# A change to a kernel

A Trainium2 kernel in raw Bass for eight cores. Each change is traced through the code before it is run; then its result is given, and at the end why.

## The inputs

From the reference program:

~~~python
D_MODEL = 1024
BATCH = 16
SEQ = 2048
DEPTH = 1
N_HEADS = 8
N_KV_HEADS = 2
HEAD_DIM = 64
Q_WIDTH = N_HEADS * HEAD_DIM
KV_WIDTH = N_KV_HEADS * HEAD_DIM
ROPE_THETA = 500000.0
ROT_FRACTION = 4
IDX_HEADS = 8
IDX_DIM = 64
IDXQ_WIDTH = IDX_HEADS * IDX_DIM
TOPK_MAX = 256
Q_BLOCK = 128
CONV_DIM = 512
CONV_WIDTH = 3
N_BRANCHES = 2
IN_SPLIT_SIZES = (Q_WIDTH, KV_WIDTH, KV_WIDTH, IDXQ_WIDTH, IDX_DIM, IDX_HEADS,
                  CONV_DIM, CONV_DIM, CONV_DIM, N_BRANCHES * D_MODEL)
IN_WIDTH = Q_WIDTH + 2 * KV_WIDTH + IDXQ_WIDTH + IDX_DIM + IDX_HEADS + 3 * CONV_DIM + N_BRANCHES * D_MODEL
N_GROUPS = 4
EXPERTS_PER_GROUP = 8
N_EXPERTS = N_GROUPS * EXPERTS_PER_GROUP
EXPERT_TOPK = 2
D_EXPERT = 512
EXPERT_BLOCK = 128
LN_EPS = 1e-5
DEEPNORM_ALPHA = (2 * DEPTH) ** 0.25
DEEPNORM_BETA = (8 * DEPTH) ** -0.25
def setup_inputs(seed: int = 0) -> dict:
    key = jax.random.key(seed)
    ks = jax.random.split(key, 20)
    nrm = jax.random.normal
    L = DEPTH
    v_lo = Q_WIDTH + KV_WIDTH
    v_hi = v_lo + KV_WIDTH
    w_in = nrm(ks[1], (L, D_MODEL, IN_WIDTH), jnp.float32) * D_MODEL ** -0.5
    w_in = w_in.at[:, :, v_lo:v_hi].multiply(DEEPNORM_BETA)
    return {
        "x": nrm(ks[0], (BATCH, SEQ, D_MODEL), jnp.float32),
        "w_in": w_in,
        "gate_bias": 0.01 * nrm(ks[2], (L, N_BRANCHES * D_MODEL), jnp.float32),
        "w_attn_up": nrm(ks[3], (L, Q_WIDTH, D_MODEL), jnp.float32) * Q_WIDTH ** -0.5 * DEEPNORM_BETA,
        "w_conv_up": nrm(ks[4], (L, CONV_DIM, D_MODEL), jnp.float32) * CONV_DIM ** -0.5 * DEEPNORM_BETA,
        "conv_w": nrm(ks[5], (L, CONV_WIDTH, CONV_DIM), jnp.float32) * CONV_WIDTH ** -0.5,
        "w_out": nrm(ks[6], (L, D_MODEL, D_MODEL), jnp.float32) * D_MODEL ** -0.5 * DEEPNORM_BETA,
        "ln1_g": 1.0 + 0.02 * nrm(ks[7], (L, D_MODEL), jnp.float32),
        "ln1_b": 0.02 * nrm(ks[8], (L, D_MODEL), jnp.float32),
        "router_group_w": nrm(ks[9], (L, D_MODEL, N_GROUPS), jnp.float32) * D_MODEL ** -0.5,
        "router_group_b": 0.01 * nrm(ks[10], (L, N_GROUPS), jnp.float32),
        "router_expert_w": nrm(ks[11], (L, N_GROUPS, D_MODEL, EXPERTS_PER_GROUP), jnp.float32) * D_MODEL ** -0.5,
        "router_expert_b": 0.01 * nrm(ks[12], (L, N_GROUPS, EXPERTS_PER_GROUP), jnp.float32),
        "w_gate_e": nrm(ks[13], (L, N_EXPERTS, D_MODEL, D_EXPERT), jnp.float32) * D_MODEL ** -0.5,
        "w_up_e": nrm(ks[14], (L, N_EXPERTS, D_MODEL, D_EXPERT), jnp.float32) * D_MODEL ** -0.5,
        "w_down_e": nrm(ks[15], (L, N_EXPERTS, D_EXPERT, D_MODEL), jnp.float32) * D_EXPERT ** -0.5 * DEEPNORM_BETA,
        "ln2_g": 1.0 + 0.02 * nrm(ks[16], (L, D_MODEL), jnp.float32),
        "ln2_b": 0.02 * nrm(ks[17], (L, D_MODEL), jnp.float32),
    }
~~~

## The kernel

This version passes the check below. Parts that the changes do not touch are left out, as marked.

~~~python
import numpy as np
import ml_dtypes
import concourse.bass as bass
import concourse.mybir as mybir
from contextlib import ExitStack
from concourse.bass_utils import run_bass_kernel_spmd
F32 = mybir.dt.float32
BF16 = mybir.dt.bfloat16
I32 = mybir.dt.int32
ALU = mybir.AluOpType
AF = mybir.ActivationFunctionType
AXX = mybir.AxisListType.X
# ... lines 13 to 18 left out
ALPHA = 2.0 ** 0.25
LN_EPS = 1e-5
# ... lines 21 to 27 stand in the diff
    at = [0] * len(parts)
    for _ in range(sum(n for _, n in parts)):
        k = min((k for k in range(len(parts)) if at[k] < parts[k][1]), key=lambda k: ((at[k] + 1) / parts[k][1], k))
        next(parts[k][0])
# ... lines 32 to 48 stand in the diff
        self.n = 0
    def up(self):
        self.n += 1
        return self.sem, 1
class Turn:
    def __init__(self):
        self.n = 0
    def take(self):
        self.n += 1
        return (self.n - 1) % 2
def index_steps(q):
    out = []
    for j in range(4 * (q % 4), 4 * (q % 4) + 4):
        length = 128 * (j + 1)
        for n in range((length + 511) // 512):
            for cp in range(4):
                out.append((j, n, cp, min(512, length - n * 512)))
    return out
def index_base(q):
    return sum(len(index_steps(k)) for k in range(q))
def tile_base(t):
    return index_base(t // 4) + sum(1 for s in index_steps(t // 4) if s[0] < t % NT)
# ... lines 71 to 82 stand in the diff
    return sum(rounds(k) - 1 for k in range(q))
def mask_groups(q):
    out = []
    for jq in range(4):
        j = 4 * (q % 4) + jq
        out += [(jq, g0, min(8, j + 1 - g0)) for g0 in range(0, j + 1, 8)]
    return out
# ... lines 90 to 98 stand in the diff
    EI = "ExternalInput"
    x_d = nc.dram_tensor("x", [2, S, D], F32, kind=EI)
# ... lines 101 to 118 left out
    xT_d = nc.dram_tensor("xT_scr", [8, 128, 8, 512], BF16, kind="Internal")
# ... lines 120 to 129 left out
    def sem(name):
        return nc.alloc_semaphore(name=name)
    whole = ExitStack()
    def sbuf(frame, name, shape, dtype):
        return frame.enter_context(nc.sbuf_tensor("s_" + name, list(shape), dtype))
    def psum(name, cols):
        return whole.enter_context(nc.psum_tensor("p_" + name, [128, cols], F32))
    P01, P23 = psum("P01", 1024), psum("P23", 1024)
    P4, P5, P6, P7 = psum("P4", 512), psum("P5", 512), psum("P6", 512), psum("P7", 512)
    PAB = (P01, P23)
    R = (P4[:, 0:512], P5[:, 0:512], P6[:, 0:512])
    YB = (P4[:, 0:512], P5[:, 0:512], P7[:, 0:512])
    Q = (P01[:, 0:512], P01[:, 512:1024], P23[:, 0:512], P23[:, 512:1024])
    consts = sbuf(whole, "consts", [128, 320], F32)
    ident_b = sbuf(whole, "ident_b", [128, 128], BF16)
# ... lines 145 to 152 left out
    fa = ExitStack()
    wtm = sbuf(fa, "wtm", [128, 8, 1352], BF16)
    cs_sb = sbuf(fa, "cs_sb", [128, 2, NT, 8], F32)
    xst = [sbuf(fa, f"xst{i}", [128, D], F32) for i in range(2)]
    xTt = [sbuf(fa, f"xTt{i}", [128, 8, 128], BF16) for i in range(2)]
    qq = [sbuf(fa, f"qq{i}", [128, 16, 64], BF16) for i in range(2)]
    rotq = [sbuf(fa, f"rotq{i}", [128, 16, 16], F32) for i in range(2)]
    kf = sbuf(fa, "kf", [128, 328], F32)
    kk1 = sbuf(fa, "kkone", [128, 3, 64], BF16)
    kk = [sbuf(fa, f"kk{i}", [128, 3, 2, 64], BF16) for i in range(2)]
    rt = [sbuf(fa, f"rt{i}", [128, 16, 8], F32) for i in range(4)]
    rk = [sbuf(fa, f"rk{i}", [128, 3, 8], F32) for i in range(4)]
    sc = [[sbuf(fa, f"sc{a}_{i}", [128, 128 * (9 + 4 * a + i)], F32) for i in range(4)] for a in range(2)]
# ... lines 166 to 175 stand in the diff
    rec = sbuf(fa, "rec", [128, 2, 4], F32)
    attn_tm = sbuf(fa, "attn_tm", [128, 4, 512], BF16)
    bst = [sbuf(fa, f"bst{i}", [128, 4, 4, 6], F32) for i in range(2)]
    mv = sbuf(fa, "mv", [128, 4, 2], F32)
    sd = sbuf(fa, "sd", [128, 4], F32)
    sa = sbuf(fa, "sa", [128, 2, 4], F32)
    am = sbuf(fa, "am", [128, 4], F32)
    wd = sbuf(fa, "wd", [128, 4], F32)
    lo4 = sbuf(fa, "lo4", [128, 4], F32)
    hs = sbuf(fa, "hs", [128, 16, 2, 4], F32)
    st8 = sbuf(fa, "st8", [128, 2, 4], F32)
    d8 = sbuf(fa, "d8", [128, 2, 4], F32)
    g4 = sbuf(fa, "g4", [128, 4], F32)
    cnt4 = sbuf(fa, "cnt4", [128, 4], F32)
    thr4 = sbuf(fa, "thr4", [128, 4], F32)
# ... lines 191 to 202 left out
    s_xTst = [sem(f"xT_stored{i}") for i in range(2)]
# ... lines 204 to 212 left out
    s_fta = sem("feat_a_copied")
# ... lines 214 to 220 stand in the diff
    s_thr = sem("count_targets_set")
# ... lines 222 to 230 left out
    s_mT = sem("mT_copied")
# ... lines 232 to 234 left out
    s_nrm = sem("attn_normalised")
    s_atr = sem("attn_transposed")
    s_aTc = sem("attnT_copied")
    s_aTst = sem("attnT_stored")
# ... lines 239 to 251 left out
    xTc = [sbuf(fb, f"xTc{i}", [128, 8, 512], BF16) for i in range(2)]
# ... lines 253 to 300 left out
    s_xTc = [sem(f"xT_loaded{i}") for i in range(2)]
# ... lines 302 to 382 left out
    PZ = ((P01[:, 0:512], P01[:, 512:1024]), (P23[:, 0:512], P23[:, 512:1024]), (P4[:, 0:512], P5[:, 0:512]), (P6[:, 0:512], P7[:, 0:512]))
# ... lines 384 to 398 stand in the diff
                u = take()
                P = PAB[u]
                if what == "X":
# ... lines 402 to 404 left out
                    for dc in range(8):
                        i = pe.transpose(P[:, dc * 128:(dc + 1) * 128], xst[t % 2][:, dc * 128:(dc + 1) * 128], ident_f)
                    i.then_inc(s_xtr, 1)
                    emptied[u] = [(s_xTa, t + 1), (s_xTd, t + 1)]
                elif what == "Q":
# ... lines 410 to 424 left out
                else:
# ... lines 426 to 431 left out
                    for c in range(8):
                        pe.transpose(bview(P)[:, c + 4 * (c // 4), :], q2[:, c * 128:(c + 1) * 128], ident_b[:])
                    for c in range(3):
                        i = pe.transpose(bview(P)[:, 12 + c, :], k2[:, c * 128:(c + 1) * 128], ident_b[:])
                    i.then_inc(s_tr2, 1)
                    emptied[u] = [(s_fta, t + 1), (s_ftd, t + 1)]
                yield
        def index(q):
            b = q // 4
            k0 = index_base(q)
            steps = index_steps(q)
            fi, fk = feat_i[q % 2], feat_k[b]
# ... lines 444 to 456 stand in the diff
                if k == 0:
                    pe.wait_ge(s_ftd, 4 * q + 4)
# ... lines 459 to 465 stand in the diff
            sum_heads(len(steps) - 1)
# ... lines 467 to 484 stand in the diff
            e0 = attn_base(q)
            n_s = 4 * c + 4
            fq, fk = feat_a[q % 4], feat_k[b]
            def weigh_values(hp, i):
                E = e0 + hp * n_s + i
# ... lines 490 to 495 stand in the diff
                            ins = pe.matmul(O[:, jj * 65:(jj + 1) * 65], lhsT=ebuf[E % 3][:, hh, jj * 128:(jj + 1) * 128],
                                            rhs=V_aug[b][:, i, hp // 2, :], start=(i == 0 and jj == 0),
                                            stop=(i == 4 * c + jj), skip_group_check=True)
                ins.then_inc(s_pv, 1)
            for hp in range(4):
                kvh = hp // 2
                for i in range(n_s):
                    off = max(0, i - 4 * c) * 128
                    u = take()
                    P = PAB[u]
                    if hp == 0 and i == 0:
                        pe.wait_ge(s_mT, mask_base(q + 1))
# ... lines 508 to 510 left out
                    pe.matmul(P[:, off:512], lhsT=fk[0:64, kvh, i * 128:(i + 1) * 128], rhs=fq[0:64, hp, off:512], start=True, stop=False)
                    pe.matmul(P[:, 512 + off:1024], lhsT=fk[64:128, kvh, i * 128:(i + 1) * 128], rhs=fq[64:128, hp, off:512], start=True, stop=False)
                    pe.matmul(P[:, off:512], lhsT=ident_b[:], rhs=mT[c % 2][:, i, off:512], start=False, stop=True)
                    pe.matmul(P[:, 512 + off:1024], lhsT=ident_b[:], rhs=mT[c % 2][:, i, off:512], start=False, stop=True).then_inc(s_s, 1)
                    emptied[u] = [(s_exp, e0 + hp * n_s + i + 1)]
                    if i > 0:
# ... lines 517 to 531 stand in the diff
                if k == 0:
                    pe.wait_ge(s_xTc[g % 2], 16 * (g // 2 + 1))
                    if g == 0:
                        pe.wait_ge(s_wfm, 48)
                        pe.wait_ge(s_exp, N_ATT)
                        pe.wait_ge(s_nrm, 32)
                        pe.wait_ge(s_aTc, 16)
                for r, col0 in ((0, k * 128), (1, 1024 + k * 128), (2, 512 + k * 128)):
# ... lines 540 to 544 left out
                    for dc in range(8):
                        ins = pe.matmul(Q[u % 4], lhsT=wfm[:, dc, col0:col0 + 128], rhs=xTc[g % 2][:, dc, :], start=(dc == 0), stop=(dc == 7))
# ... lines 547 to 679 left out
        def combine(ti):
# ... lines 681 to 692 left out
            for hf in range(2):
                pe.matmul(PZ[ti % 4][hf], lhsT=dgm[ti % 4][:, 0, :], rhs=Y0[ti % NBF][:, hf * 512:(hf + 1) * 512], start=False, stop=False)
# ... lines 695 to 701 stand in the diff
            for k in range(12):
# ... lines 703 to 713 left out
        for ex in range(NEXP):
# ... lines 715 to 723 left out
    def act_program(act):
        turn = Turn()
        def project(q):
            for what, tt in PROJECT:
                t = 4 * q + tt
                P = PAB[turn.take()]
                if what == "X":
                    act.wait_ge(s_xtr, t + 1)
                    if t >= 2:
                        act.wait_ge(s_projk, t - 1)
                        act.wait_ge(s_xTst[t % 2], 16 * (t // 2))
                    act.activation(out=xTt[t % 2][:, 0:4, :], in_=P[:, 0:512].rearrange("p (c t) -> p c t", t=128), func=AF.Copy).then_inc(s_xTa, 1)
                elif what == "Q":
                    v16 = P[:].rearrange("p (h d) -> p h d", d=64)
                    act.wait_ge(s_projq, t + 1)
                    if t >= 2:
                        act.wait_ge(s_tr2, t - 1)
                        act.wait_ge(s_ropeq, t - 1)
                    act.activation(out=rotq[t % 2][:], in_=v16[:, :, 0:16], func=AF.Copy)
                    act.activation(out=qq[t % 2][:, :, 16:64], in_=v16[:, :, 16:64], func=AF.Copy).then_inc(s_qcp, 1)
                elif what == "K":
                    act.wait_ge(s_projk, t + 1)
                    if t >= 1:
                        act.wait_ge(s_vwi, t)
                        act.wait_ge(s_kdup, t)
                    act.activation(out=kf[:], in_=P[:, 0:328], func=AF.Copy).then_inc(s_kcp, 1)
                else:
                    act.wait_ge(s_tr2, t + 1)
                    if tt == 0 and q >= 4:
                        act.wait_ge(s_aTst, 16 * (q - 3))
                    act.activation(out=feat_a[q % 4][:, :, tt * 128:(tt + 1) * 128], in_=bview(P)[:, 0:4, :], func=AF.Copy).then_inc(s_fta, 1)
                yield
        def index(q):
            k0 = index_base(q)
            steps = index_steps(q)
            def score_copy(k):
                j, n, cp, N = steps[k]
                if cp == 3:
# ... lines 762 to 770 stand in the diff
            score_copy(len(steps) - 1)
            yield
            yield
        def search(q):
            by_act = searched(q)[1]
            act.wait_ge(s_mom, q + 1)
            act.activation(out=sd[:], in_=mv[:, :, 1], func=AF.Sqrt).then_inc(s_sig, 1)
# ... lines 778 to 786 stand in the diff
                            act.wait_ge(s_st_ini, q + 1)
                            if q > 0:
                                act.wait_ge(s_mtr, mask_base(q))
                        else:
                            act.wait_ge(s_st, move_base(q) + it)
                        act.activation(out=mk[jq][:, 0:L], in_=sc[q % 2][jq][:, 0:L], func=AF.Sign, bias=st8[:, 1, jq:jq + 1], scale=1.0,
# ... lines 793 to 798 stand in the diff
                act.wait_ge(s_mtr, m + 1)
                if m == 0:
# ... lines 801 to 807 stand in the diff
        def attn(q):
            c = q % 4
            e0 = attn_base(q)
            n_s = 4 * c + 4
            for hp in range(4):
                for i in range(n_s):
                    P = PAB[turn.take()]
                    E = e0 + hp * n_s + i
                    off = max(0, i - 4 * c) * 128
                    act.wait_ge(s_s, E + 1)
                    if E >= 3:
                        act.wait_ge(s_pv, E - 2)
# ... lines 820 to 830 stand in the diff
                n = 4 * g + k
# ... lines 832 to 834 left out
                act.activation(out=cin2[k % 2][:], in_=Q[(3 * k) % 4], func=AF.Copy).then_inc(s_cin, 1)
# ... lines 836 to 843 left out
            act.activation(out=gA2[dmc % 2][:], in_=Q[0], func=AF.Sigmoid, bias=gb[:, dmc:dmc + 1], scale=1.0).then_inc(s_gA, 1)
# ... lines 845 to 847 left out
            act.activation(out=gC2[dmc % 2][:], in_=Q[1], func=AF.Sigmoid, bias=gb[:, 8 + dmc:9 + dmc], scale=1.0).then_inc(s_gC, 1)
        def back(g, k):
# ... lines 850 to 852 left out
            if 6 <= k < 10:
# ... lines 854 to 858 left out
                act.activation(out=hbf[4 * (g % 2) + jj][:], in_=ys[jj][:], func=AF.Copy).then_inc(s_hbf, 1)
                for hf in range(2):
# ... lines 861 to 864 left out
                    act.activation(out=hT[:, 4 * hf:4 * hf + 4, :], in_=R[v % 3].rearrange("p (c t) -> p c t", t=128), func=AF.Copy).then_inc(s_hT, 1)
# ... lines 866 to 871 left out
        def slots_copy(ex, st):
# ... lines 873 to 876 left out
            act.activation(out=xsT[ex % 2][:, :, st * 128:(st + 1) * 128], in_=bview(P6), func=AF.Copy).then_inc(s_xsT[0], 1)
        def gate(ex, fc):
# ... lines 879 to 882 left out
            act.activation(out=sg[fc % 2][:], in_=PAB[n % 2][:, 0:CAP], func=AF.Silu).then_inc(s_sg, 1)
        def y_copy(ex):
            for st in range(3):
                n = 3 * ex + st
                act.wait_ge(s_dn, 2 * n + 1)
                if n >= 3:
# ... lines 889 to 895 stand in the diff
            for k in range(12):
# ... lines 897 to 906 left out
        for ex in range(NEXP):
# ... lines 908 to 919 left out
    def dve_program(dve):
        step = Count(s_dv)
        turn = Turn()
        def project(q):
            for what, tt in PROJECT:
                t = 4 * q + tt
                P = PAB[turn.take()]
                if what == "X":
                    dve.wait_ge(s_xtr, t + 1)
                    if t >= 2:
                        dve.wait_ge(s_projk, t - 1)
                        dve.wait_ge(s_xTst[t % 2], 16 * (t // 2))
                    dve.tensor_copy(out=xTt[t % 2][:, 4:8, :], in_=P[:, 512:1024].rearrange("p (c t) -> p c t", t=128)).then_inc(s_xTd, 1)
                elif what == "T":
                    dve.wait_ge(s_tr2, t + 1)
                    if tt == 0 and q >= 2:
                        dve.wait_ge(s_qk, index_base(q - 1))
                    tok = slice(tt * 128, (tt + 1) * 128)
                    key = slice((t % NT) * 128, (t % NT + 1) * 128)
                    dve.tensor_copy(out=feat_i[q % 2][:, :, tok], in_=bview(P)[:, 8:12, :])
                    dve.tensor_copy(out=feat_k[q // 4][:, :, key], in_=bview(P)[:, 12:15, :]).then_inc(s_ftd, 1)
                yield
        def index(q):
            k0 = index_base(q)
            steps = index_steps(q)
            def moments(k):
                j, n, cp, N = steps[k]
                w = min(512, 128 * j - 512 * n)
                if cp == 3 and j >= 2 and w > 0:
                    dve.wait_ge(s_sc, (k0 + k) // 4 + 1)
                    dve.bn_stats(out=bst[q % 2][:, j % 4, n, :], in_=sc[q % 2][j % 4][:, n * 512:n * 512 + w]).then_inc(*step.up())
# ... lines 951 to 961 stand in the diff
            moments(len(steps) - 2)
            yield
            moments(len(steps) - 1)
            yield
        def search(q):
            c = q % 4
            by_dve, by_act = searched(q)
            n_it = rounds(q)
            def compare(it):
                dve.wait_ge(s_dv, step.n)
                dve.wait_ge(s_cnt, sign_base(q) + (it + 1) * len(by_act))
# ... lines 973 to 1008 left out
            yield
# ... lines 1010 to 1018 stand in the diff
                            dve.wait_ge(s_st_ini, q + 1)
                            if q > 0:
                                dve.wait_ge(s_mtr, mask_base(q))
                        else:
                            dve.wait_ge(s_st, move_base(q) + it)
                        dve.tensor_scalar(out=mk[jq][:, 0:L], in0=sc[q % 2][jq][:, 0:L], scalar1=st8[:, 0, jq:jq + 1], scalar2=None,
                                          op0=ALU.is_ge, op1=ALU.add, accum_out=cnt4[:, jq:jq + 1]).then_inc(*step.up())
# ... lines 1026 to 1029 left out
            dve.tensor_tensor(out=lo4[:], in0=st8[:, 0, :], in1=d8[:, 0, :], op=ALU.add).then_inc(*step.up())
            if c == 0:
# ... lines 1032 to 1037 stand in the diff
                    L = 128 * (4 * c + jq + 1)
                    if c == 0 and jq < 2:
                        dve.wait_ge(s_msk, 4 * q + jq + 1)
                        if q > 0:
                            dve.wait_ge(s_mtr, mask_base(q))
                    dve.tensor_scalar(out=mk[jq][:, 0:L], in0=sc[q % 2][jq][:, 0:L], scalar1=lo4[:, jq:jq + 1], scalar2=None,
# ... lines 1044 to 1046 left out
        def attn(q):
            n_s = 4 * (q % 4) + 4
            for hp in range(4):
                for i in range(n_s):
                    turn.take()
                    yield
                dve.wait_ge(s_pv, attn_base(q) + (hp + 1) * n_s)
                if hp == 0 and q >= 1:
                    dve.wait_ge(s_atr, 2 * q)
                if 4 * q + hp > 0:
                    dve.wait_ge(s_nrm, 4 * q + hp)
                for hh, O in ((0, P4), (1, P7)):
                    O3 = O[:, 0:260].rearrange("p (j d) -> p j d", d=65)
                    dve.reciprocal(out=rec[:, hh, :], in_=O3[:, :, 64]).then_inc(*step.up())
                dve.wait_ge(s_dv, step.n)
                for hh, O in ((0, P4), (1, P7)):
                    hd = 2 * hp + hh
                    O3 = O[:, 0:260].rearrange("p (j d) -> p j d", d=65)
                    ins = dve.tensor_tensor(out=attn_tm[:, :, hd * 64:(hd + 1) * 64], in0=O3[:, :, 0:64],
# ... lines 1066 to 1073 stand in the diff
                ycv = ycv2[k % 2]
                dve.wait_ge(s_cv, 12 * g + 3 * k + 2)
# ... lines 1076 to 1080 left out
                dve.tensor_tensor(out=u1[:, k, 2:514], in0=Q[(3 * k + 1) % 4], in1=cin2[k % 2][:], op=ALU.mult).then_inc(s_u, 1)
# ... lines 1082 to 1093 left out
                dve.tensor_tensor(out=convT[:, k, :], in0=Q[(3 * k + 2) % 4], in1=ycv[:], op=ALU.mult).then_inc(s_cT, 1)
# ... lines 1095 to 1101 left out
            dve.tensor_tensor(out=m12[dmc % 2][:], in0=Q[2], in1=gA2[dmc % 2][:], op=ALU.mult).then_inc(s_m1, 1)
            dve.wait_ge(s_ub, n + 1)
            dve.wait_ge(s_gC, n + 1)
            dve.tensor_tensor(out=m22[dmc % 2][:], in0=Q[3], in1=gC2[dmc % 2][:], op=ALU.mult).then_inc(s_m2, 1)
# ... lines 1106 to 1190 left out
        def ranked(g):
# ... lines 1192 to 1197 left out
            dve.tensor_tensor(out=base[:], in0=P7[:, 384:416], in1=base[:], op=ALU.add).then_inc(*step.up())
# ... lines 1199 to 1206 left out
        def slots_copy(ex):
# ... lines 1208 to 1211 left out
            dve.tensor_copy(out=xsT[ex % 2][:, :, 128:256], in_=bview(P6)).then_inc(s_xsT[1], 1)
        def hidden(ex, fc):
# ... lines 1214 to 1217 left out
            dve.tensor_tensor(out=hidT[ex % 2][:, fc, :], in0=PAB[n % 2][:, 512:512 + CAP], in1=sg[fc % 2][:], op=ALU.mult).then_inc(s_hid, 1)
# ... lines 1219 to 1252 left out
        dve.tensor_copy(out=ident_b[:], in_=ident_f).then_inc(s_ini_dve, 1)
        dve.memset(ones_b[:], 1.0)
        dve.tensor_copy(out=tri_b[:], in_=tri).then_inc(s_ini_dve, 1)
# ... lines 1256 to 1263 stand in the diff
            front(0, k)
# ... lines 1265 to 1275 left out
        for ex in range(NEXP):
# ... lines 1277 to 1289 left out
    def pool_program(pool):
# ... lines 1291 to 1294 left out
        def zero(zi):
            pool.dma_start(out=xs_d[zi * 128:(zi + 1) * 128, :], in_=zeros_d.ap()).then_inc(s_zero, 16)
# ... lines 1297 to 1306 left out
        def project(q):
            b = q // 4
            for what, tt in PROJECT:
                t = 4 * q + tt
                tb = t % NT
                if what == "K":
                    cosq, sinq = (cs_sb[:, a, tb, :].unsqueeze(1).to_broadcast([128, 16, 8]) for a in range(2))
                    cosk, sink = (cs_sb[:, a, tb, :].unsqueeze(1).to_broadcast([128, 3, 8]) for a in range(2))
                    k3 = kf[:, 0:192].rearrange("p (h d) -> p h d", d=64)
                    pool.wait_ge(s_qcp, t + 1)
                    if t == 0:
                        pool.wait_ge(s_cs, 32)
                    if t >= 1:
                        pool.wait_ge(s_ropeq, t)
                        pool.wait_ge(s_kdup, t)
                    rotate(rotq[t % 2][:], cosq, sinq, rt, qq[t % 2], s_ropeq)
                    pool.wait_ge(s_kcp, t + 1)
                    rotate(k3, cosk, sink, rk, kk1, s_pl)
                    step.n += 1
                    pool.tensor_copy(out=kk1[:, :, 16:64], in_=k3[:, :, 16:64]).then_inc(*step.up())
                    if t == 0:
                        pool.wait_ge(s_ini_pool, 1)
                    pool.tensor_copy(out=V_aug[b][:, tb, :, 0:64], in_=kf[:, 192:320].rearrange("p (h d) -> p h d", d=64))
                    pool.tensor_copy(out=wi_sb[b][:, tb, :], in_=kf[:, 320:328]).then_inc(s_vwi, 1)
                    pool.wait_ge(s_pl, step.n)
                    if t >= 2:
                        pool.wait_ge(s_tr2, t - 1)
                    pool.tensor_copy(out=kk[t % 2][:], in_=kk1[:].unsqueeze(2).to_broadcast([128, 3, 2, 64])).then_inc(s_kdup, 1)
                yield
        def index(q):
            b = q // 4
            k0 = index_base(q)
            steps = index_steps(q)
            def mask_future(k):
                j, n, cp, N = steps[k]
                if cp == 3 and (n + 1) * 512 >= 128 * (j + 1):
                    pool.wait_ge(s_sc, (k0 + k) // 4 + 1)
# ... lines 1344 to 1347 left out
            for k, (j, n, cp, N) in enumerate(steps):
                if j != last:
                    t = NT * b + j
                    pool.wait_ge(s_vwi, t + 1)
                    if t >= 2:
                        pool.wait_ge(s_mmd, tile_base(t - 1))
# ... lines 1354 to 1363 left out
            mask_future(len(steps) - 1)
            yield
        def search(q):
            by_dve = searched(q)[0]
            if q > 0:
                pool.wait_ge(s_mk, 4 * q - 3)
            for jq in range(4):
                L = 128 * (4 * (q % 4) + jq + 1)
                ins = pool.memset(thr4[:, jq:jq + 1], TOPK - 0.5 if jq in by_dve else 2.0 * TOPK - 1.0 - L)
            ins.then_inc(s_thr, 1)
            yield
            pool.wait_ge(s_h0, q + 1)
            for it in range(1, rounds(q)):
                ins = pool.tensor_scalar(out=hs[:, it, :, :], in0=hs[:, 0, :, :], scalar1=0.5 ** it, scalar2=0.0, op0=ALU.mult, op1=ALU.add)
            ins.then_inc(s_hs, 1)
# ... lines 1379 to 1391 stand in the diff
                    pool.wait_ge(s_cT, 4 * g)
# ... lines 1393 to 1429 left out
        for s in range(-2, 9):
# ... lines 1431 to 1447 stand in the diff
            for k in range(12):
# ... lines 1449 to 1468 left out
    def sp_program(sp):
# ... lines 1470 to 1473 left out
        def xT_store(t):
            sp.wait_ge(s_xTa, t + 1)
            sp.wait_ge(s_xTd, t + 1)
            sp.dma_start(out=xT_d[t // 4, :, :, (t % 4) * 128:(t % 4 + 1) * 128], in_=xTt[t % 2][:]).then_inc(s_xTst[t % 2], 16)
        def attn_store(q):
            sp.wait_ge(s_aTc, 2 * q + 2)
            sp.dma_start(out=attnT_d[:, :, q * 512:(q + 1) * 512], in_=feat_a[q % 4][:]).then_inc(s_aTst, 16)
# ... lines 1481 to 1486 left out
        def front(g, k):
            if k == 0:
# ... lines 1489 to 1496 stand in the diff
                    sp.dma_start(out=xTc[(g + 1) % 2][:], in_=xT_d[g + 1]).then_inc(s_xTc[(g + 1) % 2], 16)
# ... lines 1498 to 1528 left out
        sp.dma_start(out=consts[:], in_=const_d.ap()).then_inc(s_const, 16)
# ... lines 1530 to 1540 left out
                attn_store(s - 1)
        sp.wait_ge(s_mk, 32)
# ... lines 1543 to 1550 stand in the diff
        sp.dma_start(out=wout[:], in_=woutc_d.ap().rearrange("(c p) n -> p c n", p=128)).then_inc(s_wout, 16)
        sp.dma_start(out=ln1g[:], in_=lnp_d[0:1, :].partition_broadcast(128)).then_inc(s_bsm, 16)
        sp.dma_start(out=ln1b[:], in_=lnp_d[1:2, :].partition_broadcast(128)).then_inc(s_bsm, 16)
        sp.dma_start(out=wr[:], in_=wr_d.ap().rearrange("(c p) n -> p c n", p=128)).then_inc(s_bsm, 16)
# ... lines 1555 to 1562 stand in the diff
            if g == 7:
# ... lines 1564 to 1577 left out
        for ex in range(NEXP):
# ... lines 1579 to 1584 left out
        sp.dma_start(out=ln2g[:], in_=lnp_d[2:3, :].partition_broadcast(128)).then_inc(s_bsm, 16)
        sp.dma_start(out=ln2b[:], in_=lnp_d[3:4, :].partition_broadcast(128)).then_inc(s_bsm, 16)
# ... lines 1587 to 1605 left out
def _rope_tables():
    half = 8
# ... lines 1608 to 1648 left out
~~~

## The check

Each version is built for the chip and then run in the instruction-level simulator with its race detector on. The run must end, and the outputs must be finite and agree with the reference within bounds. A version can fail by a data race, a semaphore race, a deadlock, NaN or inf, wrong values, a read of memory that it has not written, or a refusal by the build. The simulator fills memory that was never written with NaN and refuses most reads of bytes that still belong to an earlier tile.

## Change 1, to the kernel above

~~~diff
--- before.py
+++ after.py
@@ -21,7 +21,7 @@
 TOPK = 256
 NEG = -1.0e30
 NBF = 8
-CASTS = (0, 1, 1, 2, 2, 2, 2, 2, 3, 3, 2)
+CASTS = (0, 0, 1, 1, 1, 2, 2, 2, 2, 2, 1)
 def bview(t, n=128):
     return t[:].bitcast(BF16).rearrange("p (c t) -> p c t", t=n)
 def weave(parts):
@@ -32,17 +32,20 @@
         at[k] += 1
     for part, _ in parts:
         assert next(part, "end") == "end"
-def stage(s, attn, index, search, project):
-    parts = []
+def stage(s, attn, index, search, mask, project):
+    first, second = [], []
     if 0 <= s - 1 < 8:
-        parts.append((attn(s - 1), attn_len(s - 1)))
+        first.append((attn(s - 1), attn_len(s - 1)))
+        second.append((mask(s - 1, True), 2))
+    if 0 <= s < 8:
+        first.append((search(s), search_len(s)))
+        second.append((mask(s, False), len(mask_groups(s)) + 1))
     if 0 <= s + 1 < 8:
-        parts.append((index(s + 1), len(index_steps(s + 1)) + 2))
-    if 0 <= s < 8:
-        parts.append((search(s), search_len(s)))
+        second.append((index(s + 1), len(index_steps(s + 1)) + 2))
     if 0 <= s + 2 < 8:
-        parts.append((project(s + 2), len(PROJECT)))
-    weave(parts)
+        second.append((project(s + 2), len(PROJECT)))
+    weave(first)
+    weave(second)
 class Count:
     def __init__(self, sem):
         self.sem = sem
@@ -71,12 +74,11 @@
 def attn_base(q):
     return sum(4 * (4 * (k % 4) + 4) for k in range(q))
 def attn_len(q):
-    return 4 * (4 * (q % 4) + 5) + 2
+    return 4 * (4 * (q % 4) + 5)
 def rounds(q):
     return 16 if q % 4 == 0 else 13
 def searched(q):
-    cols = [jq for jq in range(4) if 4 * (q % 4) + jq >= 2]
-    return cols[:len(cols) // 2], cols[len(cols) // 2:]
+    return ([2, 3], []) if q % 4 == 0 else ([0, 1], [2, 3]) if q % 4 == 1 else ([0, 1, 2], [3])
 def sign_base(q):
     return sum(rounds(k) * len(searched(k)[1]) for k in range(q))
 def move_base(q):
@@ -90,9 +92,9 @@
 def mask_base(q):
     return sum(len(mask_groups(k)) for k in range(q))
 def search_len(q):
-    return 2 + 2 * rounds(q) + 1 + len(mask_groups(q)) + 1
-PROJECT = (("X", 0), ("Q", 0), ("K", 0), ("X", 1), ("T", 0), ("Q", 1), ("K", 1), ("X", 2), ("T", 1), ("Q", 2), ("K", 2),
-           ("X", 3), ("T", 2), ("Q", 3), ("K", 3), ("T", 3))
+    return 2 + 3 * rounds(q) + 1
+PROJECT = (("X", 0), ("X", 1), ("Q", 0), ("K", 0), ("Q", 1), ("K", 1), ("X", 2), ("T", 0), ("Q", 2), ("K", 2), ("X", 3), ("T", 1),
+           ("Q", 3), ("K", 3), ("T", 2), ("T", 3))
 N_ATT = attn_base(8)
 def build_program():
     nc = bass.Bass("TRN2", target_bir_lowering=False, dynamic_dma_scratch_size=4096)
@@ -166,10 +168,10 @@
     feat_i = [sbuf(fa, f"feat_i{i}", [128, 4, 512], BF16) for i in range(2)]
     dg = [sbuf(fa, f"dg{i}", [128, 8, 128], BF16) for i in range(2)]
     rbuf = [sbuf(fa, f"rbuf{i}", [128, 2, 512], BF16) for i in range(3)]
-    feat_a = [sbuf(fa, f"feat_a{i}", [128, 4, 512], BF16) for i in range(4)]
     feat_k = [sbuf(fa, f"feat_k{i}", [128, 3, S], BF16) for i in range(2)]
     V_aug = [sbuf(fa, f"V_aug{i}", [128, NT, 2, 65], BF16) for i in range(2)]
     wi_sb = [sbuf(fa, f"wi_sb{i}", [128, NT, 8], F32) for i in range(2)]
+    feat_a = [sbuf(fa, f"feat_a{i}", [128, 4, 512], BF16) for i in range(4)]
     mk = [sbuf(fa, f"mk{i}", [128, 128 * (13 + i)], BF16) for i in range(4)]
     mT = [sbuf(fa, f"mT{i}", [128, 12 + 4 * i, 512], BF16) for i in range(2)]
     ebuf = [sbuf(fa, f"ebuf{i}", [128, 2, 512], BF16) for i in range(3)]
@@ -214,7 +216,8 @@
     s_ftd = sem("feat_i_and_k_copied")
     s_dg = sem("head_weights_on_diagonal")
     s_qk = sem("index_products")
-    s_relu = sem("relu_done")
+    s_relu_a = sem("relu_by_act")
+    s_relu_d = sem("relu_by_dve")
     s_mmd = sem("heads_summed")
     s_sc = sem("scores_copied")
     s_msk = sem("scores_masked")
@@ -384,15 +387,11 @@
     def pe_program(pe):
         turn = Turn()
         emptied = [[], []]
-        free_t = []
         def take():
             u = turn.take()
             for signal, n in emptied[u]:
                 pe.wait_ge(signal, n)
             return u
-        def take_t():
-            for signal, n in free_t:
-                pe.wait_ge(signal, n)
         def project(q):
             for what, tt in PROJECT:
                 t = 4 * q + tt
@@ -444,13 +443,20 @@
             def sum_heads(k):
                 j, n, cp, N = steps[k]
                 K = k0 + k
-                pe.wait_ge(s_relu, K + 1)
+                acc = (P5, P7)[K // 4 % 2]
+                if K % 2 == 0:
+                    pe.wait_ge(s_relu_a, K // 2 + 1)
+                else:
+                    pe.wait_ge(s_relu_d, K // 2 + 1)
                 if cp == 0:
                     pe.wait_ge(s_dg, NT * b + j + 1)
-                    if K >= 4:
-                        pe.wait_ge(s_sc, K // 4)
-                pe.matmul(P5[:, 0:N], lhsT=dg[j % 2][:, 2 * cp, :], rhs=rbuf[K % 3][:, 0, 0:N], start=(cp == 0), stop=False)
-                pe.matmul(P5[:, 0:N], lhsT=dg[j % 2][:, 2 * cp + 1, :], rhs=rbuf[K % 3][:, 1, 0:N], start=False, stop=(cp == 3)).then_inc(s_mmd, 1)
+                    if K >= 8:
+                        pe.wait_ge(s_sc, K // 4 - 1)
+                if k < 8 and cp == 0 and q >= 2:
+                    pe.wait_ge(s_nrm, 4 * q - 4)
+                    pe.wait_ge(s_aTc, 2 * q - 2)
+                pe.matmul(acc[:, 0:N], lhsT=dg[j % 2][:, 2 * cp, :], rhs=rbuf[K % 3][:, 0, 0:N], start=(cp == 0), stop=False)
+                pe.matmul(acc[:, 0:N], lhsT=dg[j % 2][:, 2 * cp + 1, :], rhs=rbuf[K % 3][:, 1, 0:N], start=False, stop=(cp == 3)).then_inc(s_mmd, 1)
             for k, (j, n, cp, N) in enumerate(steps):
                 u = take()
                 P = PAB[u]
@@ -459,7 +465,7 @@
                 tok = slice((j % 4) * 128, (j % 4 + 1) * 128)
                 pe.matmul(P[:, 0:N], lhsT=fi[0:64, cp, tok], rhs=fk[0:64, 2, n * 512:n * 512 + N], start=True, stop=True)
                 pe.matmul(P[:, 512:512 + N], lhsT=fi[64:128, cp, tok], rhs=fk[64:128, 2, n * 512:n * 512 + N], start=True, stop=True).then_inc(s_qk, 1)
-                emptied[u] = [(s_relu, k0 + k + 1)]
+                emptied[u] = [((s_relu_a, s_relu_d)[(k0 + k) % 2], (k0 + k) // 2 + 1)]
                 if k > 0:
                     sum_heads(k - 1)
                 yield
@@ -467,18 +473,31 @@
             yield
             yield
         def search(q):
-            for _ in range(2 + 2 * rounds(q) + 1):
-                yield
+            for _ in range(search_len(q)):
+                yield
+        def mask(q, output):
+            if output:
+                pe.wait_ge(s_nrm, 4 * q + 4)
+                pe.wait_ge(s_mT, mask_base(q + 1))
+                for half, pt in ((0, P6), (1, P5)):
+                    for jj in range(2):
+                        for hc in range(4):
+                            ins = pe.transpose(bview(pt)[:, 4 * jj + hc, :], attn_tm[:, 2 * half + jj, hc * 128:(hc + 1) * 128], ident_b[:])
+                    ins.then_inc(s_atr, 1)
+                    yield
+                return
             m = mask_base(q)
             yield
+            if q >= 1:
+                pe.wait_ge(s_aTc, 2 * q)
             for jq, g0, ng in mask_groups(q):
                 pe.wait_ge(s_mk, 4 * q + jq + 1)
-                take_t()
+                if m >= 2:
+                    pe.wait_ge(s_mT, m - 1)
                 for i in range(ng):
-                    ins = pe.transpose(bview(P6)[:, i, :], mk[jq][:, (g0 + i) * 128:(g0 + i + 1) * 128], ident_b[:])
+                    ins = pe.transpose(bview((P6, P4)[m % 2])[:, i, :], mk[jq][:, (g0 + i) * 128:(g0 + i + 1) * 128], ident_b[:])
                 m += 1
                 ins.then_inc(s_mtr, 1)
-                free_t[:] = [(s_mT, m)]
                 yield
         def attn(q):
             b, c = q // 4, q % 4
@@ -490,6 +509,8 @@
                 pe.wait_ge(s_exp, E + 1)
                 if i == 0 and 4 * q + hp > 0:
                     pe.wait_ge(s_nrm, 4 * q + hp)
+                if i == 0 and hp == 0:
+                    pe.wait_ge(s_sc, index_base(min(q + 2, 8)) // 4)
                 for hh, O in ((0, P4), (1, P7)):
                     for jj in range(4):
                         if i <= 4 * c + jj:
@@ -517,15 +538,6 @@
                         weigh_values(hp, i - 1)
                     yield
                 weigh_values(hp, n_s - 1)
-                yield
-            pe.wait_ge(s_nrm, 4 * q + 4)
-            for half in range(2):
-                take_t()
-                for jj in range(2):
-                    for hc in range(4):
-                        ins = pe.transpose(bview(P6)[:, 4 * jj + hc, :], attn_tm[:, 2 * half + jj, hc * 128:(hc + 1) * 128], ident_b[:])
-                ins.then_inc(s_atr, 1)
-                free_t[:] = [(s_aTc, 2 * q + half + 1)]
                 yield
         def front(g, k):
             if k < 4:
@@ -695,7 +707,7 @@
                 ins = pe.matmul(PZ[ti % 4][hf], lhsT=dgm[ti % 4][:, 1, :], rhs=Y1[ti % NBF][:, hf * 512:(hf + 1) * 512], start=False, stop=True)
             ins.then_inc(s_zs, 1)
         for s in range(-2, 9):
-            stage(s, attn, index, search, project)
+            stage(s, attn, index, search, mask, project)
         for k in range(12):
             front(0, k)
         for g in range(8):
@@ -762,9 +774,17 @@
                     act.wait_ge(s_mmd, k0 + k + 1)
                     if k == 3 and q >= 2:
                         act.wait_ge(s_mk, 4 * q - 4)
-                    act.activation(out=sc[q % 2][j % 4][:, n * 512:n * 512 + N], in_=P5[:, 0:N], func=AF.Copy).then_inc(s_sc, 1)
-            for k in range(len(steps)):
-                turn.take()
+                    acc = (P5, P7)[(k0 + k) // 4 % 2]
+                    act.activation(out=sc[q % 2][j % 4][:, n * 512:n * 512 + N], in_=acc[:, 0:N], func=AF.Copy).then_inc(s_sc, 1)
+            for k, (j, n, cp, N) in enumerate(steps):
+                K = k0 + k
+                P = PAB[turn.take()]
+                if K % 2 == 0:
+                    act.wait_ge(s_qk, K + 1)
+                    if K >= 3:
+                        act.wait_ge(s_mmd, K - 2)
+                    act.activation(out=rbuf[K % 3][:, :, 0:N], in_=P[:].rearrange("p (a n) -> p a n", a=2)[:, :, 0:N],
+                                   func=AF.Relu).then_inc(s_relu_a, 1)
                 if k > 0:
                     score_copy(k - 1)
                 yield
@@ -778,9 +798,9 @@
             yield
             yield
             for it in range(rounds(q)):
-                for half in range(2):
-                    if half < len(by_act):
-                        jq = by_act[half]
+                for turn_i in range(3):
+                    if turn_i < len(by_act):
+                        jq = by_act[turn_i]
                         L = 128 * (4 * (q % 4) + jq + 1)
                         if it == 0:
                             act.wait_ge(s_msk, 4 * q + jq + 1)
@@ -793,6 +813,14 @@
                                        accum_out=cnt4[:, jq:jq + 1]).then_inc(s_cnt, 1)
                     yield
             yield
+        def mask(q, output):
+            if output:
+                for half, pt in ((0, P6), (1, P5)):
+                    act.wait_ge(s_atr, 2 * q + half + 1)
+                    act.activation(out=feat_a[q % 4][:, :, half * 256:(half + 1) * 256].rearrange("p h (j t) -> p h j t", t=128),
+                                   in_=bview(pt)[:, 0:8, :].rearrange("p (j h) t -> p h j t", h=4), func=AF.Copy).then_inc(s_aTc, 1)
+                    yield
+                return
             m = mask_base(q)
             yield
             for jq, g0, ng in mask_groups(q):
@@ -801,7 +829,7 @@
                     act.wait_ge(s_ini_pool, 1)
                 if m == mask_base(q) and q >= 2:
                     act.wait_ge(s_s, attn_base(q - 1))
-                act.activation(out=mT[q % 2][:, g0:g0 + ng, jq * 128:(jq + 1) * 128], in_=bview(P6)[:, 0:ng, :],
+                act.activation(out=mT[q % 2][:, g0:g0 + ng, jq * 128:(jq + 1) * 128], in_=bview((P6, P4)[m % 2])[:, 0:ng, :],
                                func=AF.Identity, bias=negb[:, 0:1], scale=30000.0).then_inc(s_mT, 1)
                 m += 1
                 yield
@@ -820,11 +848,6 @@
                     act.activation(out=ebuf[E % 3][:, :, off:512], in_=P[:].rearrange("p (a n) -> p a n", a=2)[:, :, off:512],
                                    func=AF.Exp, scale=0.125).then_inc(s_exp, 1)
                     yield
-                yield
-            for half in range(2):
-                act.wait_ge(s_atr, 2 * q + half + 1)
-                act.activation(out=feat_a[q % 4][:, :, half * 256:(half + 1) * 256].rearrange("p h (j t) -> p h j t", t=128),
-                               in_=bview(P6)[:, 0:8, :].rearrange("p (j h) t -> p h j t", h=4), func=AF.Copy).then_inc(s_aTc, 1)
                 yield
         def front(g, k):
             if k < 4:
@@ -889,7 +912,7 @@
                     act.wait_ge(s_yst[n % 3], 16 * (n // 3))
                 act.activation(out=ysb[n % 3][:, 0:512], in_=YB[2 * n % 3], func=AF.Copy).then_inc(s_ylo, 1)
         for s in range(-2, 9):
-            stage(s, attn, index, search, project)
+            stage(s, attn, index, search, mask, project)
         for k in range(12):
             front(0, k)
         for g in range(8):
@@ -951,11 +974,12 @@
             for k, (j, n, cp, N) in enumerate(steps):
                 K = k0 + k
                 P = PAB[turn.take()]
-                dve.wait_ge(s_qk, K + 1)
-                if K >= 3:
-                    dve.wait_ge(s_mmd, K - 2)
-                dve.tensor_scalar(out=rbuf[K % 3][:, :, 0:N], in0=P[:].rearrange("p (a n) -> p a n", a=2)[:, :, 0:N],
-                                  scalar1=0.0, scalar2=None, op0=ALU.max).then_inc(s_relu, 1)
+                if K % 2 == 1:
+                    dve.wait_ge(s_qk, K + 1)
+                    if K >= 3:
+                        dve.wait_ge(s_mmd, K - 2)
+                    dve.tensor_scalar(out=rbuf[K % 3][:, :, 0:N], in0=P[:].rearrange("p (a n) -> p a n", a=2)[:, :, 0:N],
+                                      scalar1=0.0, scalar2=None, op0=ALU.max).then_inc(s_relu_d, 1)
                 if k >= 2:
                     moments(k - 2)
                 yield
@@ -1010,9 +1034,9 @@
             for it in range(n_it):
                 if it > 0:
                     move(it - 1)
-                for half in range(2):
-                    if half < len(by_dve):
-                        jq = by_dve[half]
+                for turn_i in range(3):
+                    if turn_i < len(by_dve):
+                        jq = by_dve[turn_i]
                         L = 128 * (4 * c + jq + 1)
                         if it == 0:
                             dve.wait_ge(s_msk, 4 * q + jq + 1)
@@ -1032,6 +1056,12 @@
                 dve.wait_ge(s_dv, step.n)
                 dve.memset(lo4[:, 0:2], -1.0e29).then_inc(*step.up())
             yield
+        def mask(q, output):
+            if output:
+                yield
+                yield
+                return
+            c = q % 4
             dve.wait_ge(s_dv, step.n)
             for jq, g0, ng in mask_groups(q):
                 if g0 == 0:
@@ -1066,8 +1096,6 @@
                                             in1=rec[:, hh, :].unsqueeze(2).to_broadcast([128, 4, 64]), op=ALU.mult)
                 ins.then_inc(s_nrm, 1)
                 yield
-            yield
-            yield
         def front(g, k):
             if k < 4:
                 n = 4 * g + k
@@ -1256,8 +1284,8 @@
         dve.memset(mv[:], 0.0)
         dve.memset(cnt4[:], 0.0).then_inc(s_ini_dve, 1)
         for s in range(-2, 9):
-            stage(s, attn, index, search, project)
-        dve.wait_ge(s_aTst, 16 * 8)
+            stage(s, attn, index, search, mask, project)
+        dve.wait_ge(s_aTc, 16)
         dve.memset(epsb[:], LN_EPS).then_inc(s_ini_dve, 1)
         dve.memset(base[:], 0.0).then_inc(s_ini_dve, 1)
         for k in range(12):
@@ -1379,13 +1407,16 @@
             yield
             for _ in range(search_len(q) - 2):
                 yield
+        def mask(q, output):
+            for _ in range(2 if output else len(mask_groups(q)) + 1):
+                yield
         def attn(q):
             for _ in range(attn_len(q)):
                 yield
         def front(g, k):
             c = g % 4
             if k == 0 and g < 6:
-                for ex in range(20 + 2 * g, 22 + 2 * g):
+                for ex in range(14 + 3 * g, 17 + 3 * g):
                     cast(ex)
             if k == 0 and c == 0:
                 if g > 0:
@@ -1431,17 +1462,17 @@
             first = sum(CASTS[:s + 2])
             for ex in range(first, first + CASTS[s + 2]):
                 cast(ex)
-            if -1 <= s < 7:
-                for zi in range(12 * s + 12, 12 * s + 24):
+            if 0 <= s < 8:
+                for zi in range(12 * s, 12 * s + 12):
                     zero(zi)
-            if s == 0:
+            if s == 1:
                 for r0 in range(0, D, 256):
                     pool.dma_start(out=wfmc_d[r0:r0 + 256, :], in_=wfm_d[r0:r0 + 256, :]).then_inc(s_wcast, 16)
-            if s == 1:
+            if s == 2:
                 for source, target in ((waup_d, waupc_d), (wcup_d, wcupc_d), (wout_d, woutc_d)):
                     pool.dma_start(out=target.ap(), in_=source.ap()).then_inc(s_wcast, 16)
-            stage(s, attn, index, search, project)
-        pool.wait_ge(s_aTst, 16 * 8)
+            stage(s, attn, index, search, mask, project)
+        pool.wait_ge(s_aTc, 16)
         for k in range(12):
             front(0, k)
         for g in range(8):
@@ -1489,8 +1520,6 @@
                 if g > 0:
                     sp.wait_ge(s_ua, 8 * g)
                 sp.dma_start(out=aTc[:], in_=attnT_d[:, :, g * 512:(g + 1) * 512]).then_inc(s_aT, 16)
-                if g == 0:
-                    sp.dma_start(out=xTc[0][:], in_=xT_d[0]).then_inc(s_xTc[0], 16)
                 if g + 1 < 8:
                     if g > 0:
                         sp.wait_ge(s_gc, 8 * g)
@@ -1543,8 +1572,10 @@
         sp.wait_ge(s_wcast, 16 * 7)
         for dst, src, signal in ((gb[:], gb_d.ap(), s_bsm), (cw[:], convw_d.ap(), s_bsm)):
             sp.dma_start(out=dst, in_=src).then_inc(signal, 16)
-        for c0 in (0, 1536, 2560):
-            c1 = {0: 1536, 1536: 2560, 2560: 3584}[c0]
+        sp.wait_ge(s_xTst[0], 16 * 16)
+        sp.wait_ge(s_xTst[1], 16 * 16)
+        sp.dma_start(out=xTc[0][:], in_=xT_d[0]).then_inc(s_xTc[0], 16)
+        for c0, c1 in ((0, 1536), (1536, 2560), (2560, 3584)):
             sp.dma_start(out=wfm[:, :, c0:c1], in_=wfmc_d[:, c0:c1].rearrange("(c p) n -> p c n", p=128)).then_inc(s_wfm, 16)
         sp.dma_start(out=waup[:], in_=waupc_d.ap().rearrange("(c p) n -> p c n", p=128)).then_inc(s_waup, 16)
         sp.dma_start(out=wcup[:], in_=wcupc_d.ap().rearrange("(c p) n -> p c n", p=128)).then_inc(s_wcup, 16)
@@ -1555,8 +1586,6 @@
         sp.dma_start(out=rb[:], in_=rb_d[0:1, :].partition_broadcast(128)).then_inc(s_bsm, 16)
         attn_store(7)
         sp.wait_ge(s_aTst, 16 * 8)
-        for i in range(2):
-            sp.wait_ge(s_xTst[i], 16 * 16)
         for k in range(12):
             front(0, k)
         for g in range(8):
~~~

### Trace

1. The hunks in order.
- `CASTS` is redistributed.
- `stage` now weaves two lists one after the other: `first` (attn, search) and `second` (mask output, mask, index, project).
- `attn_len`, `searched`, `search_len` and the `PROJECT` order change.
- `feat_a` moves within its frame.
- `s_relu` splits into `s_relu_a` and `s_relu_d`.
- PE: `take_t` is removed, `sum_heads` alternates P5/P7, and a new `mask` uses P6/P4 for mask transposes and P6/P5 for output transposes. `weigh_values` waits on `s_sc`.
- ACT: relu on even K, score copies from P5/P7, three search turns, a new `mask`.
- DVE: relu on odd K, three search turns, a new `mask`, and the `s_aTst` wait becomes `s_aTc`.
- Pool: yields, casts, zeros and weight casts move; it also waits on `s_aTc`.
- SP: the load of `xTc[0]` moves earlier, with the `s_xTst` waits.

2. Counts of casts and zeros. Old `CASTS` sums to 20, and `front` began at 20 with two per g. The new tuple sums to 0+0+1+1+1+2+2+2+2+2+1 = 14, and `range(14 + 3 * g, 17 + 3 * g)` for g 0 to 5 reaches 32. Both cover 32 experts. Zeros were `12*s+12` for s from -1 to 6, and are `12*s` for s from 0 to 7: 0 to 95 both ways.

3. Does the new project order stall? Q of t=2 on ACT waits `s_tr2` at 1; T0 stands before Q2. Q of t=3 waits for 2; T1 stands before Q3. For the next q, Q at t=5 needs 4, and T3 closes the previous q. X2 needs `s_projk` at 1, and K0 comes earlier. Pool's K at t=3 needs `s_tr2` at 2, which T1 gives. No stall here.

4. Relu split. Every `index_steps(q)` length is a multiple of 4, so K starts even. ACT gives `s_relu_a` on even K (K//2+1 increments up to that K) and DVE gives `s_relu_d` on odd K. `sum_heads` waits `K // 2 + 1` on the matching signal, and `emptied[u]` uses the same pair. Both engines still call `turn.take()` every step, so P01/P23 stay in step. The `rbuf` slot is guarded by `s_mmd >= K-2` on both writers. ACT and DVE may both read PSUM, as the Trainium skill allows, and P01 and P23 hold different banks.

5. P5/P7 alternation. Group K//4 uses P5 or P7; reuse comes two groups later. At K=8, `s_sc >= 1` says that group 0 was copied, and at K=12, `s_sc >= 2` does so for group 1. That is the right count for two accumulators.

6. P7 and P4 shared with attention: `weigh_values` waits `s_sc >= index_base(min(q+2, 8)) // 4`, so all score copies through index(q+1) are done before P7 is written. P4 is freed by `s_mT >= mask_base(q+1)`. Index must in turn not overwrite P7 before DVE's reads; `s_nrm >= 4*q - 4` covers that. It stands beside a second wait, `s_aTc >= 2*q - 2`, for P5's use by output half 1. Question: where does PE issue this wait relative to the work that raises `s_aTc`?

7. Producer of `s_aTc`: only ACT's `mask(q, True)`, two increments per q, each after `act.wait_ge(s_atr, 2 * q + half + 1)`. `s_atr` comes only from PE's `mask(q, True)`, one increment per half, with a yield after each. The old copies inside ACT's `attn` are deleted. So `s_aTc` reaches 2 only after PE has issued both halves of output(0).

8. Order within `second`. `weave` picks the smallest `(at[k] + 1) / n`, and each `next` emits one slice into that engine's in-order program. Stage s=1 has:
- `mask(0, True)` with n=2: keys 0.5 and 1.0.
- `mask(1, False)`: q=1 has j=4..7, one group each, so n=5 and keys 0.2, 0.4, 0.6, 0.8, 1.0.
- `index(2)`: j=8..11, lengths 1152 to 1536, three n each, four cp, so 48 steps, n=50 and keys 0.02, 0.04 and so on.
- `project(3)`: n=16, keys 0.0625 and so on.

9. Run on PE at s=1. Key 0.02: index(2) step k=0 issues its products. Key 0.04: step k=1 issues products, then calls `sum_heads(0)`. There k=0, cp=0, q=2, so `if k < 8 and cp == 0 and q >= 2` holds and PE emits `wait_ge(s_nrm, 4)` and `wait_ge(s_aTc, 2)`. The first is satisfied by attn(0), which was woven in `first` of the same stage. The second needs both output halves of q=0, whose keys are 0.5 and 1.0. Those transposes are behind the wait in PE's own program.

10. Can anything else raise `s_aTc` to 2? ACT in the same stage must pass `s_atr >= 1` and `s_atr >= 2`, both from PE instructions after the wait. Its value at s=1 is 0, because `mask(-1, True)` never existed: stage s=0 appends no output part, since `0 <= s - 1` is false. So PE waits for its own later instruction. ACT meanwhile reaches `score_copy` and waits `s_mmd`, which the stalled sums never deliver. No timing alters this.

11. Is the mask part itself ordered better? In `mask(1, False)` the second slice, key 0.4, emits `pe.wait_ge(s_aTc, 2 * q)`, value 2, again before output(0) half 0 at key 0.5 and half 1 at key 1.0. It would form the same cycle even without index. For q=2, with eight groups and n=9, the second slice comes at 2/9, still earlier.

12. Do earlier stages fail first? s=-2 is project(0) alone; s=-1 is index(0) with project(1), neither with an `s_aTc` wait (`q >= 2` is false). s=0 runs search(0), then mask(0, False), index(1) and project(2). mask(0, False) uses P6/P4 with `s_mT >= m - 1` from m=2, right for two banks, and index(1) uses P5/P7, so banks are disjoint. DVE issues each tile's threshold one mask slice ahead of PE's transposes of that tile, so `s_mk` is met. attn(0) at s=1 meets its `s_sc` and `s_mT` values from stage 0.

13. Remaining places. `searched` gives three DVE tiles and one ACT tile for q%4 of 2 and 3, and the `turn_i` loops of three slices match `3 * rounds(q)`. `sign_base` follows from `searched`. Moving `feat_a` and the early `xTc[0]` load affect which later buffers lie over it; the full layout is left out, and those instructions come after the stall.

14. Weighing: the cycle at s=1 is certain on every schedule and involves only printed lines: PE's `wait_ge(s_aTc, 2)` in index(2) at key 0.04 stands ahead of the transposes at keys 0.5 and 1.0 that lead to it. Nothing earlier was found to race. The forecast is a deadlock.

Verdict before the run: it deadlocks (chance of passing: 3 in 100).

### Result

The version deadlocked.

~~~text
DeadlockException: Deadlock detected!
simulate(): machine quiescent with 5 timeline(s) still parked — deadlock:
  Core 0: PE waits for ACT, ACT waits for PE.
  Core 0: PE is stuck at I-1218 (EventSemaphore, just before kernel.py:458): attnT_copied (Sem147) is 0 and must be >= 2. ACT I-17661 (Activation, kernel.py:820) would add 1, but comes 77 instructions after I-17584, where ACT is stuck; 15 more instructions would add to it.
  Core 0: ACT is stuck at I-17584 (EventSemaphore, just before kernel.py:786): index_products (Sem125) is 50 and must be >= 51. PE I-1223 (Matmult, kernel.py:467) would add 1, but comes 5 instructions after I-1218, where PE is stuck; 269 more instructions would add to it.
  Core 0: DVE is stuck at I-21931 (EventSemaphore, just before kernel.py:955): x_tile_transposed (Sem108) is 12 and must be >= 13. PE I-1236 (Matmult, kernel.py:405) would add 1, but comes 18 instructions after I-1218, where PE is stuck; 19 more instructions would add to it.
  Core 0: PL is stuck at I-27274 (EventSemaphore, just before kernel.py:1328): q_copied (Sem115) is 12 and must be >= 13. ACT I-17613 (Activation, kernel.py:755) would add 1, but comes 29 instructions after I-17584, where ACT is stuck; 19 more instructions would add to it.
  Core 0: SP is stuck at I-29030 (EventSemaphore, just before kernel.py:1508): xT_low_copied (Sem109) is 12 and must be >= 13. ACT I-17590 (Activation, kernel.py:747) would add 1, but comes 6 instructions after I-17584, where ACT is stuck; 19 more instructions would add to it.
~~~

## Trying a fix

Steps 9 to 11 found this fault: PE's I-1218 is the `attnT_copied` wait for 2 in `sum_heads(0)` of index(2). The repair must place `mask(s - 1, True)` before both its consumers; a separate weave in `stage` does so on all engines and keeps the PSUM guards.

~~~diff
--- before.py
+++ after.py
@@ -37,5 +37,4 @@
     if 0 <= s - 1 < 8:
         first.append((attn(s - 1), attn_len(s - 1)))
-        second.append((mask(s - 1, True), 2))
     if 0 <= s < 8:
         first.append((search(s), search_len(s)))
@@ -46,4 +45,6 @@
         second.append((project(s + 2), len(PROJECT)))
     weave(first)
+    if 0 <= s - 1 < 8:
+        weave([(mask(s - 1, True), 2)])
     weave(second)
 class Count:
~~~

Output(s-1) brings `s_aTc` to 2*s before `mask(s, False)` and `index(s + 1)` wait for exactly 2*s. Its own waits need only attn(s-1) and older mask copies. Each output part still yields twice and takes no turn, so the engines stay in step. The main risk is hidden later: the moved `feat_a`, the weaker `s_aTc` waits and the early `xTc[0]` load rest on a layout that is not printed. A pass is likely. Chance of passing: 83 in 100.

The patched version passed the check.

The run confirms that no engine parks any more and that the outputs agree; the patched version was not run on a chip. The patch cures the fault and keeps every wait. It gives up the mixing of the output part with index, mask and project, which the change had put in one weave. The wait in `mask(s, False)` is mended by the same edit. The moved `feat_a` and the early `xTc[0]` load were not tested alone.

## Why change 1 failed

An engine runs its stream in order, so a wait must not stand ahead of work of the same engine without which the awaited count cannot be reached. Before the change `take_t` waited only for copies of transposes that PE had already issued, and `sum_heads` had no wait on `s_aTc`. A chip would be harmed: the Trainium skill's big-picture page gives each engine its own stream, tied only by semaphores, and its hang page names unsatisfiable waits as a cause.

The trace in hindsight. The forecast was right, by the right cause. Steps 7 to 9 decided it. Step 10 is false in "ACT meanwhile reaches `score_copy` and waits `s_mmd`": ACT stops at `act.wait_ge(s_qk, K + 1)` with K=50, its relu, before any score copy of index(2).

Step 11's second cycle, in `mask(1, False)`, recounts correctly, but PE parks before it, so the run did not show it; the patched version lacks it, since the output part is woven before `second`. Step 12's claim on `s_mk` rests on left-out lines of DVE's mask. The first run shows that stage 0 completed.

To carry over. When work in one engine's program is regrouped, as by a proportional weave, compute the slot of each new or moved wait and of the same engine's instructions that the awaited count needs, directly or through another engine, and check that those instructions come first.
